# A change to a kernel

A Trainium2 kernel in raw Bass. Each change is traced through the code before it is run; then its result is given, and at the end why.

## The inputs

From the reference program:

~~~python
D_MODEL = 1024
BATCH = 1
SEQ = 1024
DEPTH = 1
DEC_BATCH = 8
DEC_SEQ = 8
PAST_LEN = 8192
PAGE_SIZE = 128
HEAD_DIM = 64
N_RET_HEADS = 8
N_ATT_HEADS = 8
RET_WIDTH = N_RET_HEADS * HEAD_DIM
ATT_WIDTH = N_ATT_HEADS * HEAD_DIM
MIX_WIDTH = RET_WIDTH + ATT_WIDTH
W_IN_COLS = 4 * RET_WIDTH + 3 * ATT_WIDTH
RET_CHUNK = 128
DIL_PATTERNS = ((128, 1), (512, 4), (2048, 16))
MAX_WINDOW = 2048
ATT_BLOCK = 128
N_BUCKETS = 32
MAX_DISTANCE = 2048
ROPE_BASE = 10000.0
D_FF = -(-8 * D_MODEL // (3 * 256)) * 256
NORM_EPS = 1e-6
GN_EPS = 1e-5
kernel_name = 'hymba_retention_dilated_swa_decoder_step'
_drawn_inputs = setup_inputs
def setup_inputs(seed: int = 0) -> dict:
    key = jax.random.key(seed)
    ks = jax.random.split(key, 20)
    f32 = jnp.float32
    L = min(MAX_WINDOW, PAST_LEN)
    nrm = lambda k, shape, s: jax.random.normal(k, shape, f32) * s
    gain = lambda k, shape: 1.0 + 0.05 * jax.random.normal(k, shape, f32)
    return {
        'x_prompt': nrm(ks[0], (BATCH, SEQ, D_MODEL), 1.0),
        'x_sample': nrm(ks[1], (DEC_BATCH, DEC_SEQ, D_MODEL), 1.0),
        'state_ret': nrm(ks[2], (DEPTH, DEC_BATCH, N_RET_HEADS, HEAD_DIM, HEAD_DIM), 1.0),
        'cache_k_win': nrm(ks[3], (DEPTH, DEC_BATCH, L, N_ATT_HEADS, HEAD_DIM), 1.0),
        'cache_v_win': nrm(ks[4], (DEPTH, DEC_BATCH, L, N_ATT_HEADS, HEAD_DIM), 1.0),
        'rel_bias': nrm(ks[5], (N_BUCKETS, N_ATT_HEADS), 0.5),
        'w_in': nrm(ks[6], (DEPTH, D_MODEL, W_IN_COLS), D_MODEL ** -0.5),
        'g_ret': gain(ks[7], (DEPTH, N_RET_HEADS, HEAD_DIM)),
        'w_out': nrm(ks[8], (DEPTH, MIX_WIDTH, D_MODEL), MIX_WIDTH ** -0.5),
        'g_pre_mix': gain(ks[9], (DEPTH, D_MODEL)),
        'g_post_mix': gain(ks[10], (DEPTH, D_MODEL)),
        'g_pre_ffn': gain(ks[11], (DEPTH, D_MODEL)),
        'g_post_ffn': gain(ks[12], (DEPTH, D_MODEL)),
        'w_gu': nrm(ks[13], (DEPTH, D_MODEL, 2 * D_FF), D_MODEL ** -0.5),
        'w_down': nrm(ks[14], (DEPTH, D_FF, D_MODEL), D_FF ** -0.5),
    }
def setup_inputs(seed=0):
    import zlib
    import numpy as np
    out = dict(_drawn_inputs(seed))
    spreads = {}
    factors = {}
    for name, (base, spread) in spreads.items():
        noise = np.random.default_rng([zlib.crc32(name.encode()), seed]).standard_normal(out[name].shape)
        drawn = base * np.exp(spread * noise) if base else spread * noise
        out[name] = __import__('jax').numpy.asarray(drawn.astype(out[name].dtype))
    for name, factor in factors.items():
        out[name] = (out[name] * factor).astype(out[name].dtype)
    return out
~~~

## The kernel

This version passes the check below. Parts that the changes do not touch are left out, as marked.

~~~python
import numpy as np
from contextlib import ExitStack
import concourse.bass as bass
from concourse import mybir
F32 = mybir.dt.float32
F32R = mybir.dt.float32r
ALU = mybir.AluOpType
ACT = mybir.ActivationFunctionType
AXX = mybir.AxisListType.X
D_MODEL, SEQ, DEC_B, DEC_T, PAST = 1024, 1024, 8, 8, 8192
HD, NH, NPAIR = 64, 8, 4
WID = NH * HD
ZC = 7 * WID
L = 2048
# ... lines 15 to 19 left out
TT = PT + 1
# ... lines 21 to 42 left out
def shape_constants():
# ... lines 44 to 48 left out
    pos[PT, 128 - NS:] = PAST + np.arange(NS) % DEC_T
# ... lines 50 to 58 left out
    age[PT, 128 - NS:] = np.arange(NS) % DEC_T + 1
# ... lines 60 to 65 left out
    same = (n[:, None] // DEC_T == n[None, :] // DEC_T)
    c["c_mask_s"] = (same & (n[None, :] >= n[:, None])).astype(np.float32)
    c["c_last_s"] = np.exp(DEC_T * np.repeat(lg[None], NS, 0)).astype(np.float32)
    c["c_chunk_s"] = np.exp(DEC_T * pairs).astype(np.float32)
    c["c_bmask"] = (n[:, None] // DEC_T == np.arange(DEC_B)[None]).astype(np.float32)
# ... lines 71 to 75 left out
    rows += [np.where(p < DEC_T, L + p, 10 * L)]
    rows = np.stack(rows)
    dist = L + np.arange(DEC_T)[None, :, None] - rows[:, None, :]
    by_t = np.zeros((9, N_BUCKETS + 1, STILES * 128), np.float32)
    by_t[:DEC_T] = pattern_rows(dist.transpose(1, 0, 2)).reshape(N_BUCKETS + 1, DEC_T, -1).transpose(1, 0, 2)
    c["c_dist_s"] = by_t.reshape(3, 3 * (N_BUCKETS + 1), -1).transpose(1, 0, 2)
    c["c_whose"] = np.repeat(np.eye(3, dtype=np.float32), N_BUCKETS + 1, 0)
    return {k: np.ascontiguousarray(v) for k, v in c.items()}
def copy_windows(eng, A, kept, row, n):
    flat = lambda name: A[name][0].rearrange("b l h d -> b (l h d)")
# ... lines 86 to 91 stand in the diff
    for _ in range(n):
        pe.matmul(bank, x, w, start=True, stop=True)
def spread(ap, shape):
    return ap.unsqueeze(2).broadcast_to(shape)
TAB_ROWS = 128
ORDER = (2, 0, 1, 3, 4, 5, 6)
ROTATED, GATED, SCALED = (1, 2), 3, 4
# ... lines 99 to 104 left out
        self.A, self.base = A, nc.sbuf_base
# ... lines 106 to 120 left out
def in_projection(nc, A, z, h_hi, h_lo, ident, kept, tab_row, tab, ret):
    GROUPS = ZC // WID
    HK = KT // 2
# ... lines 124 to 126 left out
    at = lambda k, t: TT * k + t
    pooled = lambda k: k in ROTATED or k == GATED
    high_at = lambda t: slice(t * 128, t * 128 + 128) if t < PT else slice(SEQ + NS, SEQ + 2 * NS)
    low_at = lambda t: slice(t * 128, t * 128 + 128) if t < PT else slice(SEQ, SEQ + NS)
    with ExitStack() as ctx:
        sb = lambda n, s, d=F32: ctx.enter_context(nc.sbuf_tensor(n, s, d))
        ps = lambda n, s: ctx.enter_context(nc.psum_tensor(n, s, F32))
        sem = lambda n: nc.alloc_semaphore("p1_" + n)
# ... lines 135 to 155 left out
        turned, hg_ready, hi_ready, lo_ready = map(sem, ("turned", "hg_ready", "hi_ready", "lo_ready"))
        w_hi_ready, w_lo_ready = sem("w_hi_ready"), sem("w_lo_ready")
        z_done, z_evac, part_ready, pool_out = sem("z_done"), sem("z_evac"), sem("part_ready"), sem("pool_out")
# ... lines 159 to 168 left out
        with nc.Block() as block:
# ... lines 170 to 226 left out
            def _(pool):
# ... lines 228 to 234 left out
                def finish(k, t):
                    n, m = at(k, t), at(k - 1, t)
                    pool.wait_ge(z_evac, n + 1)
                    if k in ROTATED:
                        pool.tensor_tensor(part[:, n % 2], part[:, n % 2], turned_part[:, n % 2],
                                           ALU.add).then_inc(part_ready, 1)
# ... lines 241 to 248 left out
                for t in range(TT):
                    n = tile_rows(t)
                    for q in range(2):
                        pool.wait_ge(hi_ready, 2 * t + q + 1)
                        ks = slice(HK * q, HK * q + HK)
                        dst = (h_lo if t < PT else h_hi)[:, ks, low_at(t)]
                        pool.tensor_tensor(dst, hg[:, q, :, 0:n], h_hi[:, ks, high_at(t)].bitcast(F32),
# ... lines 256 to 264 stand in the diff
                    act.wait_ge(x_landed[t % 2], 16 * (t // 2 + 1))
                    act.activation(squares[t % 2][own(t)], xt[t % 2][own(t)], ACT.Square,
                                   accum_out=stat[own(t), 0, t:t + 1]).then_inc(squared, 1)
                def split_weights(k, q):
# ... lines 269 to 272 left out
                def take_low(k):
                    n = at(k, PT)
                    act.wait_ge(z_done, n + 1)
                    if k > 0:
                        act.wait_ge(z_evac, at(k - 1, PT) + 1)
                    act.copy(sums[NS:128, :], z_ps[n % 3][0:NS, :]).then_inc(sample_low, 1)
                def evacuate(k, t):
# ... lines 280 to 288 left out
                    if k == GATED:
                        act.wait_ge(z_evac, n)
                        act.wait_ge(pool_out, at(k - 1, t) - 1)
                        act.activation(part[own(t), n % 2].rearrange("p h d -> p (h d)"), src, ACT.Silu, scale=rstd).then_inc(z_evac, 1)
                    elif k == SCALED:
                        act.wait_ge(share_ready, 1)
                        act.activation(out_slot(act, k, t)[own(t)], src, ACT.Copy, scale=stat[own(t), 3, t:t + 1]).then_inc(z_evac, 1)
                    else:
                        act.activation(out_slot(act, k, t)[own(t)], src, ACT.Copy, scale=rstd).then_inc(z_evac, 1)
# ... lines 298 to 323 left out
            def _(dve):
                def mean(t):
                    dve.wait_ge(squared, t + 1)
                    dve.tensor_scalar(stat[:, 1, t:t + 1], stat[:, 0, t:t + 1], 1.0 / D_MODEL, EPS,
                                      ALU.mult, ALU.add).then_inc(mean_ready, 1)
# ... lines 329 to 454 left out
class DistanceTables:
    K, KEYS = N_BUCKETS + 1, STILES * 128
    rows = staticmethod(lambda g: 66 if g == 2 else 99)
    def __init__(self, nc, ctx, A, tab, bias_p, bias_s):
        sb = lambda n, s, d=F32: ctx.enter_context(nc.sbuf_tensor(n, s, d))
        sem = lambda n: nc.alloc_semaphore("p0_" + n)
        self.A, self.tab, self.bias_p, self.bias_s = A, tab, bias_p, bias_s
# ... lines 462 to 508 left out
def retention(nc, A, z, mix, ident, ret, state_p, tab, bias_p, bias_s, kept_on, stored, sout_ready, ahead):
    with ExitStack() as ctx:
        sb = lambda n, s, d=F32: ctx.enter_context(nc.sbuf_tensor(n, s, d))
        ps = lambda n, s: ctx.enter_context(nc.psum_tensor(n, s, F32))
        sem = lambda n: nc.alloc_semaphore("p2_" + n)
# ... lines 514 to 551 left out
        with nc.Block() as block:
# ... lines 553 to 578 left out
            def _(pool):
# ... lines 580 to 584 left out
                def late(t):
# ... lines 586 to 809 left out
def prompt_attention(nc, A, z, mix_t, bias, ident, q_n, k_n, qk_landed, clear, ahead, second_keys, spare, retained, state_s, S_out, sout_ready):
    UNITS, LAST = NPAIR * PT, NPAIR * PT - 1
# ... lines 812 to 823 left out
    with ExitStack() as ctx:
        sb = lambda n, s, d=F32: ctx.enter_context(nc.sbuf_tensor(n, s, d))
        ps = lambda n, s: ctx.enter_context(nc.psum_tensor(n, s, F32))
        sem = lambda n: nc.alloc_semaphore("p3_" + n)
# ... lines 828 to 1063 left out
def sample_attention(nc, A, z, mix_t, bias_s, ident, K, V_first, q_n, K_landed, V_landed, q_landed, out, w_b):
    RING, GROUPS, EARLY_KEYS = 4, 3, 7
# ... lines 1066 to 1078 left out
    with ExitStack() as ctx:
        sb = lambda n, s, d=F32: ctx.enter_context(nc.sbuf_tensor(n, s, d))
        ps = lambda n, s: ctx.enter_context(nc.psum_tensor(n, s, F32))
        sem = lambda n: nc.alloc_semaphore("p4_" + n)
# ... lines 1083 to 1278 left out
PIECE = 4 * D_MODEL
HELD = KT // 2
class Layout:
# ... lines 1282 to 1285 left out
    LATE = M_SPLIT + 4 * PIECE
# ... lines 1287 to 1289 left out
    BLOCK, SUM = PIECE // 2, 4 * 4 * 384
# ... lines 1291 to 1297 left out
    RAW_D = S4 + 2 * SUM
    T_GU = RAW_D + 2 * PIECE
    STAT = T_GU + 2 * BLOCK
    S2, S3 = LATE, LATE + 2 * SUM
    T_LAST = SMALL + 640
    SPARE = H
# ... lines 1304 to 1323 left out
        at = lambda n, s, o, d=F32: nc.alloc_sbuf_tensor_at(n, s, d, offset=o)
        self.A, self.mix, self.mix_t = A, mix, mix_t
# ... lines 1326 to 1356 left out
class OutProjection:
    def __init__(self, nc, ctx, A, x_mid, h, ident, inputs, w_b):
        at = lambda n, s, o, d=F32: nc.alloc_sbuf_tensor_at(n, s, d, offset=o)
        ps = lambda n, s: ctx.enter_context(nc.psum_tensor(n, s, F32))
        sem = lambda n: nc.alloc_semaphore("p5_" + n)
        self.A, self.x_mid, self.h, self.ident, self.inputs, self.w_b = A, x_mid, h, ident, inputs, w_b
        self.m_hi = at("m_hi", [128, 2, KT, 128], Layout.M_SPLIT, F32R)
        self.m_lo = at("m_lo", [128, 2, KT, 128], Layout.M_SPLIT + 2 * PIECE, F32R)
        late = lambda n, s, i: at(n, s, Layout.LATE + i * PIECE)
# ... lines 1366 to 1381 left out
    HK = KT // 2
# ... lines 1383 to 1584 left out
class Count:
    GROUPS = D_FF // 256
# ... lines 1587 to 1590 left out
    CHAINS = 2 * (GROUPS - 1)
    chain = staticmethod(lambda g, h: 2 * (g - 1) + h)
    first = staticmethod(lambda sub, h, q: 4 * sub + 2 * h + q)
    @classmethod
    def gate_up(cls, g, h, i):
        return cls.FIRST + cls.PER * (g - 1) + (12 + i if h else i if i < 4 else i + 4)
# ... lines 1597 to 1603 left out
    def made(cls, g, h, j):
        return 6 + 26 * (g - 1) + (15 + j if h else j if j < 6 else j + 4) + 1
# ... lines 1606 to 1609 left out
    def stepped(cls, s, pair=3):
        p, g = divmod(s, cls.GROUPS)
        n = 6 + 26 * (cls.GROUPS - 1) + (cls.GROUPS + 3) * p + (4 if s >= cls.SUMMED_AT else 0) + g + 1
        return n + pair if g == cls.GROUPS - 1 else n
    @classmethod
    def ended(cls, pair):
        return cls.stepped(cls.GROUPS * P3 - 1) + pair + 1
    @classmethod
    def used(cls, n):
        if n < cls.FIRST:
            return 3 if n < 4 else 6
        if n < cls.END:
# ... lines 1622 to 1624 left out
            return cls.made(g, 1, cls.CLOSES[r - 12]) if r >= 12 else cls.made(g, 0, cls.CLOSES[r if r < 4 else r - 4])
        m = n - cls.END
        if 2 * cls.SUMMED_AT <= m < 2 * cls.SUMMED_AT + 4:
            return cls.summed(cls.GROUPS - 1, m - 2 * cls.SUMMED_AT)
        return cls.stepped((m if m < 2 * cls.SUMMED_AT else m - 4) // 2)
def out_and_ffn(nc, A, z, x_mid, h, f_d, wt_d, ident, kept, inputs, w_b):
    HK, SUB, GROUPS = KT // 2, 2, Count.GROUPS
# ... lines 1632 to 1640 stand in the diff
        Count.gate_up, Count.down, Count.made, Count.summed, Count.stepped, Count.ended)
    with ExitStack() as ctx:
        at = lambda n, s, o, d=F32: nc.alloc_sbuf_tensor_at(n, s, d, offset=o)
        ps = lambda n, s: ctx.enter_context(nc.psum_tensor(n, s, F32))
        out = OutProjection(nc, ctx, A, x_mid, h, ident, inputs, w_b)
        sem = lambda n: nc.alloc_semaphore("p6_" + n)
# ... lines 1647 to 1652 left out
        raw_d = at("raw_d", [128, SUB, D_MODEL], Layout.RAW_D)
        t2, t3, t4 = (at(n, [128, HK, 128], o) for n, o in (("t2", Layout.T_GU + Layout.BLOCK), ("t3", Layout.T_GU), ("t4", Layout.T_LAST)))
# ... lines 1655 to 1662 left out
        f_sums = [at(f"f_sum{i}", [128, 512], Layout.SPARE + i * Layout.BLOCK) for i in range(4)]
        t_down = [at(f"t_down{i}", [128, 512], o) for i, o in enumerate(
# ... lines 1665 to 1681 left out
        raw_landed, step_landed = [sem(f"raw_landed{i}") for i in range(2)], [sem(f"step_landed{i}") for i in range(4)]
        last_landed, x_landed = [sem(f"last_landed{i}") for i in range(2)], [sem(f"x_landed{i}") for i in range(2)]
        (first_landed, down_landed, g_landed, f_stored, f_sum_stored, t_stored, y_stored) = map(
            sem, ("first_landed", "down_landed", "g_landed", "f_stored", "f_sum_stored", "t_stored", "y_stored"))
        (half_set, s2_formed, s_formed, s3_formed, s_hi_ready, s3_hi_ready, s_ready, s3_ready) = map(
            sem, ("half_set", "s2_formed", "s_formed", "s3_formed", "s_hi_ready", "s3_hi_ready", "s_ready", "s3_ready"))
        (hi_ready, lo_ready, t_ready, done, held_ready, silu_ready, c_ready, f_ready, f_s_hi, f_s_ready, f_sum_ready,
         t_down_ready) = map(sem, ("hi_ready", "lo_ready", "t_ready", "done", "held_ready", "silu_ready", "c_ready", "f_ready",
                                   "f_s_hi", "f_s_ready", "f_sum_ready", "t_down_ready"))
# ... lines 1691 to 1697 left out
        part_of = lambda hh, q, sub: raw[hh][:, HK * q:HK * q + HK, 128 * sub:128 * sub + 128]
        f_cols = {0: ((0, 384, 0),), 1: ((512, 384, 0),), 2: ((384, 128, 0), (896, 192, 128))}
        c_cols = lambda c: slice(CHUNKS[c][0], CHUNKS[c][0] + CHUNKS[c][1])
        early, late = slice(512, 1024), slice(0, 512)
        def gate_up_source(g, hh, i):
            return (part_of(hh, 0, 0), part_of(hh, 1, 0), t2[:, :, :], part_of(hh, 0, 1), t3[:, :, :], part_of(hh, 0, 0),
                    t4[:, :, :], part_of(hh, 1, 1))[i]
# ... lines 1705 to 1722 left out
        with nc.Block() as block:
            @block.sync
            def _(sp):
# ... lines 1726 to 1730 left out
                def load_gate_up(g, hh):
                    if g == 1:
                        sp.wait_ge(lo_ready, Count.FIRST)
                    else:
                        sp.wait_ge(lo_ready, gate_up(g - 1, hh, 7) + 1)
                    c = hh * D_FF + 256 * g
                    sp.dma_start(raw[hh][:, :, :], w_gu[:, :, c:c + 256]).then_inc(raw_landed[hh], 16)
                def load_down(g):
                    if g:
                        sp.wait_ge(t_down_ready, 4 * g)
                        sp.wait_ge(lo_ready, down(g - 1, 3) + 1)
                    sp.dma_start(raw_d[:, :, :], A["w_down"][0, 256 * g:256 * g + 256, :].rearrange("(s p) n -> p s n", p=128)
                                 ).then_inc(down_landed, 16)
                def store_f(g):
                    sp.wait_ge(f_ready, 6 * g + 6)
                    for p, sub, cols in ((P1, 0, late), (P2, 1, late), (P4, 1, early)):
                        sp.dma_start(f_d[p, g], f[:, sub, cols]).then_inc(f_stored, 16)
                def store_f_sums(g):
                    for n, p in enumerate((P5, P6, P3, P7)):
                        sp.wait_ge(f_sum_ready, 4 * g + n + 1)
                        sp.dma_start(f_d[p, g], f_sums[n][:, :]).then_inc(f_sum_stored, 16)
                def store_t(g):
                    for n in range(4):
                        sp.wait_ge(t_down_ready, 4 * g + n + 1)
                        sp.dma_start(wt_d[n, g], t_down[n][:, :]).then_inc(t_stored, 16)
                def load_operands(p, g, dst, landed):
                    if p in (P1, P2, P4):
                        sp.wait_ge(f_stored, 48 * g + 48)
                    else:
                        sp.wait_ge(f_sum_stored, 64 * g + 64)
# ... lines 1761 to 1764 left out
                    else:
                        sp.wait_ge(t_stored, 64 * g + 64)
                        sp.dma_start(dst[:, 1, :], wt_d[{P7: 0, P6: 1, P4: 2, P5: 3}[p], g]).then_inc(landed, 16)
                def load_step(s):
                    if s < 4:
                        sp.wait_ge(lo_ready, gate_up(LAST, s // 2, 7) + 1)
                    else:
                        sp.wait_ge(lo_ready, Count.step(s - 4) + 2)
                    load_operands(s // GROUPS, s % GROUPS, raw_step[s % 4], step_landed[s % 4])
                def load_last(g):
                    if g >= 2:
                        sp.wait_ge(last_lo_ready, 2 * g - 2)
                    else:
                        sp.wait_ge(done, made(LAST, 1, 10))
# ... lines 1779 to 1785 left out
                for hh in range(2):
                    c = hh * D_FF + 128
                    sp.dma_start(raw[hh][:, :, 128:256], w_gu[:, :, c:c + 128]).then_inc(raw_landed[hh], 16)
                out.store_last(sp)
                load_down(0)
# ... lines 1791 to 1796 stand in the diff
                        load_gate_up(g + 1, 0)
# ... lines 1798 to 1817 stand in the diff
                sp.wait_ge(c_ready, 3 * Count.CHAINS)
                sp.dma_start(g_post[:, :], A["g_post_ffn"][0].partition_broadcast(128)).then_inc(g_landed, 16)
                load_x(0)
                load_x(1)
# ... lines 1822 to 1831 left out
                        load_x(i + 2)
                sp.wait_ge(y_stored, 16 * TT)
            @block.gpsimd
            def _(pool):
# ... lines 1836 to 1880 stand in the diff
                    pool.tensor_tensor(s_rest[2][:, :, :], *lo, ALU.subtract).then_inc(s3_formed, 1)
                    pool.wait_ge(s3_formed, 2)
                    pool.tensor_tensor(s_sum[2][:, :, :], s_sum[2][:, :, :], s_rest[2][:, :, :], ALU.add).then_inc(s3_formed, 1)
                def root(i):
# ... lines 1885 to 1891 left out
                pool.wait_ge(out.lo_ready, out.half(PT, 1))
                out.all_stored(pool)
                difference_of_rows()
                for n, (p_out, s_out) in enumerate((("k_prompt", "ks_sample"), ("v_prompt", "vs_sample"))):
                    cols = slice((5 + n) * WID, (6 + n) * WID)
# ... lines 1897 to 1925 stand in the diff
            @block.scalar
            def _(act):
                def split(n):
                    if n >= RING:
                        act.wait_ge(done, Count.used(n - RING))
                    if n < Count.FIRST:
                        if n < 4:
                            act.wait_ge(first_landed, 64)
                        else:
                            act.wait_ge(raw_landed[n // 2 % 2], 16)
                    act.copy(in_slot(slot_hi, n), source(n)).then_inc(hi_ready, 1)
                def split_ahead(n):
                    if n < Count.END:
                        g, r = (n - Count.FIRST) // Count.PER + 1, (n - Count.FIRST) % Count.PER
                        if 4 <= r < 8:
                            act.wait_ge(down_landed, 16 * g)
                        else:
                            hh, i = r // 12, r - 12 if r >= 12 else r if r < 4 else r - 4
                            act.wait_ge(raw_landed[hh], 16 * g + 16)
                            if i in (2, 4, 5, 6):
                                act.wait_ge(t_ready, 4 * Count.chain(g, hh) + {4: 1, 2: 2, 6: 3, 5: 4}[i])
                    else:
                        m = n - Count.END
                        if 2 * Count.SUMMED_AT <= m < 2 * Count.SUMMED_AT + 4:
                            act.wait_ge(down_landed, 16 * GROUPS)
# ... lines 1951 to 1956 left out
                def unit(u):
                    sub, c = divmod(u, 3)
                    n = CHUNKS[c][1]
                    act.wait_ge(done, u + 1)
                    act.activation(silu[:, sub, c_cols(c)], gate_ps[u % 2][:, 0:n], ACT.Silu).then_inc(silu_ready, 1)
                def sample_high(g, sub):
                    act.wait_ge(f_ready, 6 * g + ((3, 6) if g == 0 else (2, 5))[sub])
                    if g:
                        act.wait_ge(done, summed(g - 1, 3))
                    act.copy(f_s[:, sub, 0:NS], f[:, sub, SEQ:NTOK]).then_inc(f_s_hi, 1)
                def hold(g, hh, k):
                    c = Count.chain(g, hh)
                    act.wait_ge(done, made(g, hh, (0, 4, 6)[k]))
# ... lines 1970 to 1972 left out
                def silu_of_sum(g, k, sub, chunk):
                    act.wait_ge(c_ready, 3 * Count.chain(g, 0) + k + 1)
                    cols = silu[:, sub, c_cols(chunk)]
                    act.activation(cols, cols, ACT.Silu).then_inc(silu_ready, 1)
                def silu_of_bank(g, j, product, bank, sub, chunk):
                    act.wait_ge(done, made(g, 0, product))
                    act.wait_ge(f_ready, 6 * g)
                    act.activation(silu[:, sub, c_cols(chunk)], bank[:, 0:CHUNKS[chunk][1]], ACT.Silu).then_inc(silu_ready, 1)
                def copy_pairs(product, first, tiles, cols):
                    for i in range(4):
                        act.wait_ge(done, stepped(GROUPS * product + LAST, i))
                        act.copy(y[tiles[i]][:, cols], pair_a[i]).then_inc(y_copied, 1)
                def split_last(m):
                    g = m // 2
                    act.wait_ge(last_landed[g % 2], 32 * (g // 2) + 32)
                    if m == 0:
                        act.wait_ge(f_sum_stored, 64 * GROUPS)
# ... lines 1990 to 2063 left out
                for s in range(STEPS):
                    if s == Count.SUMMED_AT:
                        for m in range(4):
                            split_ahead(down(LAST, m) + LEAD)
                        act.wait_ge(done, summed(LAST, 3))
                        act.wait_ge(f_stored, 48 * GROUPS)
                        act.wait_ge(f_sum_ready, 4 * GROUPS)
# ... lines 2071 to 2078 left out
                    if s == GROUPS * P1 + LAST:
                        copy_pairs(P1, 0, LATE_TILES, slice(0, 512))
                    if s == GROUPS * P6 + LAST:
                        copy_pairs(P6, 4, LATE_TILES, slice(512, 1024))
                    if s == GROUPS * P7 + LAST:
                        act.wait_ge(t_stored, 64 * GROUPS)
                        copy_pairs(P7, 8, EARLY_TILES, slice(512, 1024))
                    if s == GROUPS * P4 + LAST:
                        copy_pairs(P4, 12, EARLY_TILES, slice(0, 512))
# ... lines 2088 to 2090 left out
            def _(dve):
                def low(n):
                    dve.wait_ge(hi_ready, n + 1)
                    dve.tensor_tensor(in_slot(slot_lo, n), source(n), in_slot(slot_hi, n).bitcast(F32), ALU.subtract).then_inc(lo_ready, 1)
# ... lines 2095 to 2097 left out
                def times(g, j, bank, sub, chunk):
# ... lines 2099 to 2102 left out
                    x.then_inc(f_ready, 1)
                def unit(u):
                    times(0, u, up_ps[u % 2], *divmod(u, 3))
                def sample_low_part(g, sub):
                    dve.wait_ge(f_s_hi, 2 * g + sub + 1)
                    dve.tensor_tensor(f_s[:, sub, NS:128], f[:, sub, SEQ:NTOK], f_s[:, sub, 0:NS].bitcast(F32),
                                      ALU.subtract).then_inc(f_s_ready, 1)
                def add_gate(g, k, product, sub, chunk):
                    dve.wait_ge(done, made(g, 0, product))
                    dve.wait_ge(held_ready, 3 * Count.chain(g, 0) + (1, 3, 2)[k])
                    dve.tensor_tensor(silu[:, sub, c_cols(chunk)], chain_b[:, 0:384], held[:, (0, 2, 1)[k], :], ALU.add).then_inc(c_ready, 1)
                def add_up(g, k, product, j, sub, chunk):
                    to = slice(f_cols[chunk][0][0], f_cols[chunk][0][0] + 384)
                    c = Count.chain(g, 1)
                    dve.wait_ge(done, made(g, 1, product))
                    dve.wait_ge(held_ready, 3 * c + (1, 3, 2)[k])
                    dve.tensor_tensor(f[:, sub, to], chain_b[:, 0:384], held[:, (0, 2, 1)[k], :], ALU.add).then_inc(c_ready, 1)
# ... lines 2120 to 2125 stand in the diff
                        dve.wait_ge(y_copied, copied + i + 1)
                        cols = slice(0, 512) if product == P2 else slice(512, 1024)
                        dve.tensor_tensor(y[tiles[i]][:, cols], y[tiles[i]][:, cols], pair_b[i], ALU.add).then_inc(y_added, 1)
                def low_last(m):
                    dve.wait_ge(last_hi_ready, m + 1)
                    dve.tensor_tensor(last_lo[m][:, :], raw_last[m // 2 % 2][:, m % 2, :], last_hi[m][:, :].bitcast(F32),
                                      ALU.subtract).then_inc(last_lo_ready, 1)
                def finish(i):
# ... lines 2134 to 2136 left out
                    dve.tensor_scalar(stat[rows, 1, t:t + 1], stat[rows, 0, t:t + 1], 1.0 / D_MODEL, EPS,
                                      ALU.mult, ALU.add).then_inc(mean_ready, 1)
# ... lines 2139 to 2143 left out
                    dve.tensor_tensor(y[t][rows, :], y[t][rows, :], x_m[i % 2][rows, :], ALU.add).then_inc(y_ready, 1)
                def sums_of_rows():
                    (a21, a22), (a21_lo, a22_lo) = ((part[0, 1][:, :, :].bitcast(F32), part[1, 1][:, :, :].bitcast(F32)) for part in (h.hi, h.lo))
                    dve.tensor_tensor(s_sum[0][:, :, :], a21, a22, ALU.add).then_inc(s2_formed, 1)
                    dve.tensor_tensor(s_rest[0][:, :, :], a21_lo, a22_lo, ALU.add).then_inc(s2_formed, 1)
                    dve.wait_ge(s2_formed, 2)
                    dve.tensor_tensor(s_sum[0][:, :, :], s_sum[0][:, :, :], s_rest[0][:, :, :], ALU.add).then_inc(s2_formed, 1)
                def less_first_rows():
# ... lines 2152 to 2154 left out
                    dve.tensor_tensor(s_rest[1][:, :, :], s_sum[0][:, :, :], a11, ALU.subtract).then_inc(s2_formed, 1)
                    dve.wait_ge(s2_formed, 4)
                    dve.tensor_tensor(s_sum[1][:, :, :], s_rest[1][:, :, :], a11_lo, ALU.subtract).then_inc(s_formed, 1)
                    dve.wait_ge(s_formed, 1)
                    dve.tensor_tensor(s_rest[3][:, :, :], a12, s_sum[1][:, :, :], ALU.subtract).then_inc(s2_formed, 1)
                    dve.wait_ge(s2_formed, 5)
                    dve.tensor_tensor(s_sum[3][:, :, :], s_rest[3][:, :, :], a12_lo, ALU.add).then_inc(s_formed, 1)
                def low_of_sum(n, i):
                    dve.wait_ge(s_hi_ready, n + 1)
                    dve.tensor_tensor(s_lo[i][:, :, :], s_sum[i][:, :, :], s_hi[i][:, :, :].bitcast(F32), ALU.subtract).then_inc(s_ready, 1)
# ... lines 2165 to 2170 left out
                dve.wait_ge(out.lo_ready, out.half(PT, 1))
                out.all_stored(dve)
                sums_of_rows()
                unit(2)
                less_first_rows()
# ... lines 2176 to 2186 stand in the diff
                sample_low_part(0, 1)
                for g in range(1, GROUPS):
                    for i in range(8):
# ... lines 2190 to 2198 stand in the diff
                            add_gate(g, 2, 10, 1, 0)
                    for i in range(8):
                        low_ahead(gate_up(g, 1, i) + LEAD)
                        if i == 1:
                            dve.wait_ge(f_stored, 48 * g)
                            dve.wait_ge(f_sum_ready, 4 * g)
# ... lines 2205 to 2210 stand in the diff
                        if i == 6:
                            dve.wait_ge(done, made(g, 1, 8))
                            times(g, 3, chain_a, 0, 1)
                        if i == 7:
                            dve.wait_ge(done, made(g, 1, 9))
# ... lines 2216 to 2221 stand in the diff
                            low_ahead(down(LAST, m) + LEAD)
                        for c in range(2):
                            cols = slice(512 * c, 512 * c + 512)
                            dve.wait_ge(sample_low, c + 1)
                            dve.tensor_tensor(y[PT][0:NS, cols], sample_ps[c][0:NS, :], y[PT][0:NS, cols], ALU.add).then_inc(folded, 1)
# ... lines 2227 to 2234 left out
                    if s == GROUPS * P2 + LAST:
                        add_pairs(P2, 0, LATE_TILES, 0)
                    if s == GROUPS * P5 + LAST:
# ... lines 2238 to 2240 left out
                for i in range(4):
                    t = LATE_TILES[i]
                    dve.wait_ge(done, ended(i))
                    dve.wait_ge(y_copied, 4 + i + 1)
                    dve.tensor_tensor(y[t][:, early], y[t][:, early], pair_b[i], ALU.add).then_inc(y_added, 1)
# ... lines 2246 to 2249 left out
            def _(pe):
                def first_unit(u):
                    sub, c = divmod(u, 3)
                    n = CHUNKS[c][1]
                    if u >= 2:
                        pe.wait_ge(f_ready, u - 1)
# ... lines 2256 to 2267 left out
                    mm.then_inc(done, 1)
                def product(n, bank, x, fresh):
# ... lines 2270 to 2276 left out
                    mm.then_inc(done, 1)
                def sample_products(g):
                    pe.wait_ge(f_s_ready, 2 * g + 2)
                    for m in range(4):
                        sub, c = divmod(m, 2)
                        n = down(g, m)
                        pe.wait_ge(lo_ready, n + 1)
# ... lines 2284 to 2287 left out
                def chain(g, hh):
                    c = Count.chain(g, hh)
                    n = [gate_up(g, hh, i) for i in range(8)]
                    pe.wait_ge(lo_ready, n[0] + 1)
                    if hh:
                        pe.wait_ge(silu_ready, 6 * g + 4)
                    else:
                        pe.wait_ge(f_ready, 6 * g if g == 1 else 6 * g - 2)
                    product(n[0], chain_a, moving[P1], True)
                    product(n[0], rest_ps[0], first_rows[0, 2], True)
                    pe.wait_ge(lo_ready, n[1] + 1)
                    if c:
                        pe.wait_ge(c_ready, 3 * c)
                    product(n[1], chain_b, moving[P2], True)
                    product(n[1], rest_ps[0], first_rows[1, 2], False)
                    pe.wait_ge(lo_ready, n[2] + 1)
                    pe.wait_ge(held_ready, 3 * c + 1)
                    if c == 0:
                        pe.wait_ge(s_ready, 1)
                    product(n[2], chain_a, moving[P6], False)
                    pe.wait_ge(lo_ready, n[3] + 1)
                    if hh:
                        pe.wait_ge(silu_ready, 6 * g + 5)
                    else:
                        pe.wait_ge(f_ready, 6 * g if g == 1 else 6 * g - 1)
                    product(n[3], rest_ps[1], first_rows[0, 2], True)
                    if not hh:
                        sample_products(g - 1)
                    pe.wait_ge(lo_ready, n[4] + 1)
                    pe.wait_ge(held_ready, 3 * c + 2)
                    if c == 0:
                        pe.wait_ge(s3_ready, 1)
                    product(n[4], chain_a, moving[P7], False)
                    pe.wait_ge(lo_ready, n[5] + 1)
                    pe.wait_ge(c_ready, 3 * c + 1)
                    if c == 0:
                        pe.wait_ge(s_ready, 3)
                    product(n[5], chain_b, moving[P5], True)
                    pe.wait_ge(lo_ready, n[6] + 1)
                    pe.wait_ge(held_ready, 3 * c + 3)
                    product(n[6], chain_a, moving[P4], False)
                    pe.wait_ge(lo_ready, n[7] + 1)
                    product(n[7], rest_ps[1], first_rows[1, 2], False)
                    pe.wait_ge(c_ready, 3 * c + 2)
                    product(n[7], chain_b, moving[P3], False)
# ... lines 2333 to 2392 left out
def hymba_layer(nc, A):
# ... lines 2394 to 2400 left out
    kept = nc.alloc_semaphore("kept")
# ... lines 2402 to 2454 left out
    A = {n: nc.dram_tensor(n, a.shape, mybir.dt.from_np(a.dtype), kind="ExternalInput").ap() for n, a in arrays.items()}
    for n, shape in OUTPUTS.items():
        A[n] = nc.dram_tensor(n, shape, F32, kind="ExternalOutput").ap()
# ... lines 2458 to 2460 left out
~~~

## The check

Each version is built for the chip and then run in the instruction-level simulator with its race detector on. The run must end, and the outputs must be finite and agree with the reference within bounds. A version can fail by a data race, a semaphore race, a deadlock, NaN or inf, wrong values, a read of memory that it has not written, or a refusal by the build. The simulator fills memory that was never written with NaN and refuses most reads of bytes that still belong to an earlier tile.

## Change 1, to the kernel above

~~~diff
--- before.py
+++ after.py
@@ -86,6 +86,7 @@
     for new, old in (("ks_sample", "cache_k_win"), ("vs_sample", "cache_v_win")):
         eng.dma_start(flat(new)[:, bass.ds(row * WID, n * WID)],
                       flat(old)[:, bass.ds(row * WID + DEC_T * WID, n * WID)]).then_inc(kept, 16)
+SHARE, COPIED_FIRST = (L - DEC_T) // 60, 24
 def tile_rows(t):
     return 128 if t < PT else NS
 def keep_awake(pe, bank, x, w, n):
@@ -256,9 +257,18 @@
                                            ALU.subtract).then_inc(lo_ready, 1)
                     rstd(t)
                 pool.wait_ge(ret.tab_landed, ret.TABS)
+                def copies(k, t):
+                    n = at(k, t) - TT
+                    if n % 2 and n < 2 * COPIED_FIRST:
+                        copy_windows(pool, A, kept, n // 2 * SHARE, SHARE)
                 for k in (*ROTATED, GATED):
                     for t in range(TT):
                         finish(k, t)
+                        copies(k, t)
+                for k in range(GATED + 1, GROUPS):
+                    for t in range(TT):
+                        pool.wait_ge(z_evac, at(k, t) + 1)
+                        copies(k, t)
             @block.scalar
             def _(act):
                 def square(t):
@@ -1632,9 +1642,9 @@
     LAST, RING, LEAD = GROUPS - 1, Count.RING, 6
     LATE_PAIRS = 2
     STEPS = GROUPS * P3
+    PACED = [(24 + 8 * n // 5, 24 + 8 * (n + 1) // 5) for n in range(Count.CHAINS)]
     EARLY_TILES, LATE_TILES = (3, 4, 5, 7), (0, 1, 2, 6)
     FINAL = (PT, 3, 4, 0, 5, 1, 7, 2, 6)
-    SHARE = (L - DEC_T) // 60
     w_gu = A["w_gu"][0].rearrange("(k p) n -> p k n", p=128)
     at_rows = lambda t: slice(0, tile_rows(t))
     gate_up, down, made, summed, stepped, ended = (
@@ -1791,6 +1801,7 @@
                 load_gate_up(1, 0)
                 load_gate_up(1, 1)
                 out.all_stored(sp)
+                store_t(0)
                 for g in range(1, GROUPS):
                     store_f(g - 1)
                     if g < LAST:
@@ -1798,20 +1809,19 @@
                     else:
                         load_step(0)
                         load_step(1)
+                    load_down(g)
                     store_f_sums(g - 1)
-                    store_t(g - 1)
-                    load_down(g)
                     if g < LAST:
                         load_gate_up(g + 1, 1)
                     else:
                         load_step(2)
                         load_step(3)
+                    store_t(g)
                 store_f(LAST)
                 load_step(4)
                 load_step(5)
                 store_f_sums(LAST)
                 load_step(6)
-                store_t(LAST)
                 load_step(7)
                 sp.wait_ge(f_stored, 48 * GROUPS)
                 sp.wait_ge(f_sum_ready, 4 * GROUPS)
@@ -1836,45 +1846,6 @@
                 def copies(n, m):
                     for i in range(n, m):
                         copy_windows(pool, A, kept, i * SHARE, SHARE)
-                def third(g, hh):
-                    c = Count.chain(g, hh)
-                    pool.wait_ge(raw_landed[hh], 16 * g + 16)
-                    if c:
-                        pool.wait_ge(lo_ready, gate_up(*((g, 0) if hh else (g - 1, 1)), 4) + 1)
-                    pool.tensor_tensor(t3[:, :, :], part_of(hh, 1, 1), part_of(hh, 0, 1), ALU.subtract).then_inc(t_ready, 1)
-                    pool.wait_ge(t_ready, 4 * c + 1)
-                    pool.tensor_tensor(t2[:, :, :], t3[:, :, :], part_of(hh, 0, 0), ALU.add).then_inc(t_ready, 1)
-                def fourth(g, hh):
-                    c = Count.chain(g, hh)
-                    pool.wait_ge(t_ready, 4 * c + 2)
-                    if c:
-                        pool.wait_ge(lo_ready, gate_up(*((g, 0) if hh else (g - 1, 1)), 6) + 1)
-                    pool.tensor_tensor(t4[:, :, :], part_of(hh, 1, 0), t2[:, :, :], ALU.subtract).then_inc(t_ready, 1)
-                    pool.wait_ge(lo_ready, gate_up(g, hh, 0) + 1)
-                    pool.tensor_tensor(part_of(hh, 0, 0), part_of(hh, 0, 1), part_of(hh, 0, 0), ALU.subtract).then_inc(t_ready, 1)
-                def sums_of_f(g):
-                    pool.wait_ge(f_ready, 6 * g + 6)
-                    if g:
-                        pool.wait_ge(f_sum_stored, 64 * g)
-                    else:
-                        pool.wait_ge(s_ready, 3)
-                    pool.tensor_tensor(f_sums[0][:, :], f[:, 0, early], f[:, 1, early], ALU.add).then_inc(f_sum_ready, 1)
-                    pool.wait_ge(f_sum_ready, 4 * g + 1)
-                    pool.tensor_tensor(f_sums[1][:, :], f_sums[0][:, :], f[:, 0, late], ALU.subtract).then_inc(f_sum_ready, 1)
-                    pool.wait_ge(f_sum_ready, 4 * g + 2)
-                    pool.tensor_tensor(f_sums[2][:, :], f[:, 1, late], f_sums[1][:, :], ALU.subtract).then_inc(f_sum_ready, 1)
-                    pool.tensor_tensor(f_sums[3][:, :], f[:, 0, late], f[:, 0, early], ALU.subtract).then_inc(f_sum_ready, 1)
-                def differences_of_down(g):
-                    pool.wait_ge(down_landed, 16 * g + 16)
-                    if g:
-                        pool.wait_ge(t_stored, 64 * g)
-                    left, right = slice(0, 512), slice(512, 1024)
-                    pool.tensor_tensor(t_down[0][:, :], raw_d[:, 1, right], raw_d[:, 0, right], ALU.subtract).then_inc(t_down_ready, 1)
-                    pool.wait_ge(t_down_ready, 4 * g + 1)
-                    pool.tensor_tensor(t_down[1][:, :], t_down[0][:, :], raw_d[:, 0, left], ALU.add).then_inc(t_down_ready, 1)
-                    pool.wait_ge(t_down_ready, 4 * g + 2)
-                    pool.tensor_tensor(t_down[2][:, :], raw_d[:, 1, left], t_down[1][:, :], ALU.subtract).then_inc(t_down_ready, 1)
-                    pool.tensor_tensor(t_down[3][:, :], raw_d[:, 0, right], raw_d[:, 0, left], ALU.subtract).then_inc(t_down_ready, 1)
                 def difference_of_rows():
                     hi, lo = ((part[0, 0][:, :, :].bitcast(F32), part[0, 1][:, :, :].bitcast(F32)) for part in (h.hi, h.lo))
                     pool.tensor_tensor(s_sum[2][:, :, :], *hi, ALU.subtract).then_inc(s3_formed, 1)
@@ -1897,29 +1868,17 @@
                     pool.dma_start(A[p_out][0, 0].rearrange("s h d -> s (h d)"), z[0:SEQ, cols]).then_inc(kept, 16)
                     pool.dma_start(A[s_out][0, :, L - DEC_T:L].rearrange("b t h d -> b t (h d)"),
                                    z[SEQ:NTOK, cols].rearrange("(b t) c -> b t c", b=DEC_B)).then_inc(kept, 16)
-                third(1, 0)
                 pool.wait_ge(s3_hi_ready, 1)
                 pool.tensor_tensor(s_lo[2][:, :, :], s_sum[2][:, :, :], s_hi[2][:, :, :].bitcast(F32), ALU.subtract).then_inc(s3_ready, 1)
-                fourth(1, 0)
                 for g in range(1, GROUPS):
-                    copies(4 * g - 4, 4 * g - 2)
-                    third(g, 1)
-                    sums_of_f(g - 1)
-                    fourth(g, 1)
-                    copies(4 * g - 2, 4 * g)
-                    differences_of_down(g - 1)
-                    if g < LAST:
-                        third(g + 1, 0)
-                        fourth(g + 1, 0)
-                sums_of_f(LAST)
-                differences_of_down(LAST)
+                    for hh in range(2):
+                        pool.wait_ge(done, made(g, hh, 1))
+                        copies(*PACED[2 * g - 2 + hh])
                 pool.wait_ge(half_set, 2)
                 root(0)
-                for p in range(5):
-                    pool.wait_ge(done, stepped(GROUPS * p))
-                    copies(40 + 4 * p, 42 + 4 * p)
+                for p in range(4):
                     pool.wait_ge(done, stepped(GROUPS * p + 5))
-                    copies(42 + 4 * p, 44 + 4 * p)
+                    copies(56 + p, 57 + p)
                 for i in range(1, TT):
                     root(i)
                 pool.wait_ge(kept, 16 * (4 + 2 * 60))
@@ -2120,6 +2079,46 @@
                     dve.wait_ge(c_ready, 3 * c + k + 1)
                     dve.wait_ge(silu_ready, 6 * g + j + 1)
                     dve.tensor_tensor(f[:, sub, to], f[:, sub, to], silu[:, sub, c_cols(chunk)], ALU.mult).then_inc(f_ready, 1)
+                def third(g, hh):
+                    c = Count.chain(g, hh)
+                    dve.wait_ge(raw_landed[hh], 16 * g + 16)
+                    if c:
+                        dve.wait_ge(lo_ready, gate_up(*((g, 0) if hh else (g - 1, 1)), 4) + 1)
+                    dve.tensor_tensor(t3[:, :, :], part_of(hh, 1, 1), part_of(hh, 0, 1), ALU.subtract).then_inc(t_ready, 1)
+                    dve.wait_ge(t_ready, 4 * c + 1)
+                    dve.tensor_tensor(t2[:, :, :], t3[:, :, :], part_of(hh, 0, 0), ALU.add).then_inc(t_ready, 1)
+                def fourth(g, hh):
+                    c = Count.chain(g, hh)
+                    dve.wait_ge(t_ready, 4 * c + 2)
+                    if c:
+                        dve.wait_ge(lo_ready, gate_up(*((g, 0) if hh else (g - 1, 1)), 6) + 1)
+                    dve.tensor_tensor(t4[:, :, :], part_of(hh, 1, 0), t2[:, :, :], ALU.subtract).then_inc(t_ready, 1)
+                    dve.wait_ge(lo_ready, gate_up(g, hh, 0) + 1)
+                    dve.tensor_tensor(part_of(hh, 0, 0), part_of(hh, 0, 1), part_of(hh, 0, 0), ALU.subtract).then_inc(t_ready, 1)
+                def sums_of_f(g):
+                    dve.wait_ge(f_ready, 6 * g + 6)
+                    if g:
+                        dve.wait_ge(f_sum_stored, 64 * g)
+                    else:
+                        dve.wait_ge(s_ready, 3)
+                        dve.wait_ge(s3_formed, 3)
+                    dve.tensor_tensor(f_sums[0][:, :], f[:, 0, early], f[:, 1, early], ALU.add).then_inc(f_sum_ready, 1)
+                    dve.wait_ge(f_sum_ready, 4 * g + 1)
+                    dve.tensor_tensor(f_sums[1][:, :], f_sums[0][:, :], f[:, 0, late], ALU.subtract).then_inc(f_sum_ready, 1)
+                    dve.wait_ge(f_sum_ready, 4 * g + 2)
+                    dve.tensor_tensor(f_sums[2][:, :], f[:, 1, late], f_sums[1][:, :], ALU.subtract).then_inc(f_sum_ready, 1)
+                    dve.tensor_tensor(f_sums[3][:, :], f[:, 0, late], f[:, 0, early], ALU.subtract).then_inc(f_sum_ready, 1)
+                def differences_of_down(g):
+                    dve.wait_ge(down_landed, 16 * g + 16)
+                    if g:
+                        dve.wait_ge(t_stored, 64 * g)
+                    left, right = slice(0, 512), slice(512, 1024)
+                    dve.tensor_tensor(t_down[0][:, :], raw_d[:, 1, right], raw_d[:, 0, right], ALU.subtract).then_inc(t_down_ready, 1)
+                    dve.wait_ge(t_down_ready, 4 * g + 1)
+                    dve.tensor_tensor(t_down[1][:, :], t_down[0][:, :], raw_d[:, 0, left], ALU.add).then_inc(t_down_ready, 1)
+                    dve.wait_ge(t_down_ready, 4 * g + 2)
+                    dve.tensor_tensor(t_down[2][:, :], raw_d[:, 1, left], t_down[1][:, :], ALU.subtract).then_inc(t_down_ready, 1)
+                    dve.tensor_tensor(t_down[3][:, :], raw_d[:, 0, right], raw_d[:, 0, left], ALU.subtract).then_inc(t_down_ready, 1)
                 def add_pairs(product, first, tiles, copied):
                     for i in range(4):
                         dve.wait_ge(done, stepped(GROUPS * product + LAST, i))
@@ -2176,11 +2175,14 @@
                 sample_low_part(0, 0)
                 low_of_sum(0, 1)
                 unit(3)
+                third(1, 0)
                 for n in range(8, 12):
                     low(n)
+                fourth(1, 0)
                 low_of_sum(1, 0)
                 unit(4)
                 low_of_sum(2, 3)
+                differences_of_down(0)
                 unit(5)
                 low(12)
                 low(13)
@@ -2190,9 +2192,14 @@
                         low_ahead(gate_up(g, 0, i) + LEAD)
                         if i == 1:
                             add_gate(g, 0, 2, 0, 0)
+                        if i == 2:
+                            third(g, 1)
                         if i == 3:
+                            fourth(g, 1)
                             for m in range(4):
                                 low_ahead(down(g - 1, m) + LEAD)
+                        if i == 4:
+                            sums_of_f(g - 1)
                         if i == 5:
                             add_gate(g, 1, 7, 1, 1)
                         if i == 7:
@@ -2205,6 +2212,12 @@
                             add_up(g, 0, 2, 0, 0, 0)
                             dve.wait_ge(done, made(g, 1, 3))
                             times(g, 1, rest_ps[0], 0, 2)
+                        if i == 2 and g < LAST:
+                            third(g + 1, 0)
+                        if i == 3 and g < LAST:
+                            fourth(g + 1, 0)
+                        if i == 6:
+                            differences_of_down(g)
                         if i == 5:
                             sample_low_part(g, 0)
                             add_up(g, 1, 7, 2, 1, 1)
@@ -2216,6 +2229,7 @@
                             times(g, 4, rest_ps[1], 1, 2)
                             add_up(g, 2, 10, 5, 1, 0)
                     sample_low_part(g, 1)
+                sums_of_f(LAST)
                 for s in range(STEPS):
                     if s == Count.SUMMED_AT:
                         for m in range(4):
~~~

### Trace

1. The diff, hunk by hunk.
   - `SHARE, COPIED_FIRST` become module names: 2040 // 60 = 34 and 24.
   - `in_projection` pool: new `copies(k, t)`, plus waits on `z_evac` for k = 4..6; DMAs that increment `kept`.
   - `out_and_ffn` constants: `PACED` is added, the local `SHARE` goes.
   - SP: `store_t(0)` comes before the group loop, `load_down(g)` before `store_f_sums(g - 1)`, and `store_t(g)` ends the body.
   - Pool: the helpers `third`, `fourth`, `sums_of_f`, `differences_of_down` and their calls go; copies are paced on `done`.
   - DVE: the same four helpers are defined (t2, t3, t4, raw, f_sums, t_down; `t_ready`, `f_sum_ready`, `t_down_ready`).
   - DVE calls: before the loop, in the two inner loops over i, and `sums_of_f(LAST)` after them.

2. Copies in the projection. `ORDER` has 7 entries, so with `at = TT * k + t` and TT = 9, k = 1..6 gives n = 0..53. Odd n below 48 gives 24 calls with n // 2 = 0..23, at rows 0, 34, .., 782. `finish` already waits on `z_evac` for n + 1, the same form as the added wait. `SHARE` is defined at module level before use. The rows are disjoint from the later ones.

3. Copies in the feed-forward part. D_FF is 2816 (11 × 256), so GROUPS = 11 and CHAINS = 20. `PACED` runs (24, 25), (25, 27), .., and ends at 24 + 8 × 20 // 5 = 56. The tail adds 56, 57, 58, 59. With the first 24 that is 60 shares of 34 rows, or 2040 rows, each once. Two DMAs each give 120 increments of 16, matching `16 * (4 + 2 * 60)`. Any intermediate use of `kept` lies in lines left out.

4. SP order. `store_t(0)` needs `t_down_ready` 1..4, from `differences_of_down(0)` on DVE before `unit(5)`; that needs `down_landed` 16, and `load_down(0)` is issued earlier on SP. `load_down(g)` for g = 1 needs `t_down_ready` 4 and `lo_ready >= down(0, 3) + 1`. For the index: `split_ahead` places down at r = 4..7, so `down(0, 3)` is FIRST + 7. Nothing in this queue alone forms a cycle.

5. Numbering, needed for the moved waits. `first(sub, h, q) = 4 * sub + 2 * h + q` covers 0..7, so FIRST = 8. The loop `for n in range(8, 12): low(n)` fits this: those are `gate_up(1, 0, 0..3)`. `gate_up` with h = 1 reaches 12 + 7 = 19, so PER = 20. For g = 1: gate 0..3 are n = 8..11, down 0..3 are 12..15, gate 4..7 are 16..19, and up 0..7 are 20..27.

6. `third(1, 0)` and `fourth(1, 0)` before the loop. c = 0, so the reuse waits are skipped. `third` waits for `raw_landed[0]` at 32; `load_gate_up(1, 0)` needs `lo_ready` 8, from lows 0..7. `fourth` waits for `lo_ready >= gate_up(1, 0, 0) + 1` = 9 after `low(8)`..`low(11)` give 12. `low(10)` reads t2, made by the preceding `third`. These waits are satisfied in order.

7. `third(1, 1)` at i == 2 of the gate loop. It waits for `lo_ready >= gate_up(1, 0, 4) + 1` = 17. Before the loop `low(12)` and `low(13)` bring `lo_ready` to 14. With LEAD = 6 the calls are low_ahead(14) at i = 0, 15 at i = 1, and 16 at i = 2, since `gate_up(1, 0, 2) + 6` = 16. `lo_ready` is 17 and the wait is met with nothing to spare. The last reader of t3 as item 4 is n = 16, so the overwrite is ordered as well.

8. `fourth(1, 1)` at i == 3. The body is:
   `low_ahead(gate_up(g, 0, i) + LEAD)`, then `fourth(g, 1)`, then `for m in range(4): low_ahead(down(g - 1, m) + LEAD)`.
   low_ahead(17) runs, since `gate_up(1, 0, 3) + 6` = 11 + 6. `lo_ready` is at most 18. Inside `fourth`, c = `chain(1, 1)` = 1, so it executes `dve.wait_ge(lo_ready, gate_up(g, 0, 6) + 1)`. `gate_up(1, 0, 6)` = 8 + 10 = 18, so the target is 19. Can something other than this queue supply item 18? The increment sits in `low(n)`, a `dve.tensor_tensor(...).then_inc(lo_ready, 1)`, and item 18 is the first call of the loop after `fourth`: `down(0, 0) + 6` = 12 + 6 = 18. DVE waits for its own later instruction.

9. Could `low_ahead`, whose body is left out, emit more than one item? The call indices are 14, 15, 16, 17, then 18..21 from the down loop, then `gate_up(1, 0, 4) + 6` = 22 at i = 4. They cover every item exactly once, so one low per call is the only reading consistent with the numbering of `lo_ready`. The second wait of `fourth` is further off: `lo_ready >= gate_up(1, 1, 0) + 1` = 21, against 18. In the earlier form the Pool engine sat on these waits while DVE went on; the Trainium skill's overview says engines have separate instruction streams, so moving the wait into the producing stream removes that freedom.

10. Middle and last trips. For g = 5, base = 88: `lo_ready` is 98 at i == 3 and the first wait wants 99. For g = 10, base = 188: 198 against 199. The miss repeats, but g = 1 already stops it. `fourth(g + 1, 0)` in the up loop at i == 3 has `lo_ready` = base + 22 against targets base + 19 and base + 21, so that call site would be satisfied.

11. Remaining places. `sums_of_f(g - 1)` at i == 4 precedes the up-loop wait on `f_sum_ready` 4g and would feed it. `s3_formed` 3 covers the Pool subtractions that form s_sum and s_rest and read rows of `h` that f_sums overwrite. `differences_of_down(g)` at i == 6 needs `load_down(g)`, which SP issues before `store_f_sums`. All operands of the moved operations are SBUF fp32 tiles and fit VectorE. The Pool waits inside the helpers travelled with them.

12. Weighing. The DVE stream stops at `fourth(1, 1)` with `lo_ready` 18 against 19 on every schedule, and no other queue can raise it. Scalar, PE and SP then run out of their own conditions. No data fault is certain earlier. The forecast is a deadlock.

Verdict before the run: it deadlocks (chance of passing: 3 in 100).

### Result

The version deadlocked.

~~~text
DeadlockException: Deadlock detected!
simulate(): machine quiescent with 13 timeline(s) still parked — deadlock:
  Core 0: DVE waits for an instruction of its own.
  The program has branches, so an instruction said to be still to come may never run.
  Core 0: DVE is stuck at I-9448 (TensorTensor, kernel.py:2095): p6_lo_ready (Sem216) is 18 and must be >= 19. DVE I-9452 (TensorTensor, kernel.py:2053) would add 1, but comes 2 instructions after this wait, on the same engine; 325 more instructions would add to it.
  Core 0: PL is stuck at I-7304 (DMACopy, kernel.py:87): p6_done (Sem218) is 18 and must be >= 23. PE I-12077 (Matmult, kernel.py:2289) would add 1, but comes 12 instructions after I-12065, where PE is st
~~~

## Trying a fix

Step 8 found it: the DVE line, `p6_lo_ready` 18 against 19, is `fourth(1, 1)` waiting ahead of its own supplier. The Pool line's 18 and 23 belong to `p6_done`; that message is cut. Only DVE increments `lo_ready`, so its order must change.

~~~diff
--- before.py
+++ after.py
@@ -2196,7 +2196,7 @@
                             third(g, 1)
                         if i == 3:
-                            fourth(g, 1)
                             for m in range(4):
                                 low_ahead(down(g - 1, m) + LEAD)
+                            fourth(g, 1)
                         if i == 4:
                             sums_of_f(g - 1)
~~~

For g = 1 the down loop lifts `lo_ready` from 18 to 22, over both targets of `fourth`, 19 and 21. The lows moved forward, items 18 to 21, need nothing from it: `t4` and the first `part_of` difference serve items 26 and 25. Later groups shift by 20. The remaining risk is a memory overlap in left-out lines, likely for `t_down`, which `differences_of_down(0)` now writes earlier, or a hidden use of `kept`. Chance of passing: 77 in 100.

The patched version passed the check.

The run confirms that the reordered calls end the deadlock and that the check finds no second fault; the patched version was not run on a chip. It is a cure: both waits of `fourth` on `lo_ready` stay, and the helpers remain on DVE. `fourth(g, 1)` only gives way to four conversions. The forecast's risks rested on left-out lines and did not appear. The printed call of `fourth(g + 1, 0)` needs no mend.

## Why change 1 failed

A wait on the engine that alone raises its semaphore can be met only by increments that come earlier in that engine's stream. The rule comes from the code and the message. Before the change `fourth` ran on Pool, which could block while DVE went on converting. A chip would hang too: the Trainium skill's hang-debugging page lists unsatisfiable semaphore waits as a cause of hangs.

The trace in hindsight. The forecast of a deadlock was right, by the right cause, and step 8 decided it. Step 9 rested on the left-out body of `low_ahead`, inferred from the item numbering; the count in the message agrees with one item per call. Steps 6 and 7 held, since DVE got as far as `fourth(1, 1)`. The later trips in step 10 were never reached in the failing run. The pass of the patched version shows that the other moved helpers and the copy schedule, taken together, carry no second fault that this check finds.

To carry over. When work moves to the engine that itself raises the semaphore it waits on, count that semaphore at each new call site from the increments already issued on that engine, and from those that other engines can still supply, if any raise it. The target must not need, directly or through another engine, an instruction that comes later in the same stream.
